# GLA chunk-pair output: block-diagonal score tiles, full-height intra matmuls and one PSUM bank per head

A Trainium2 kernel in Tile, reviewed for correctness before it was run.

## The reference

~~~python
import jax, jax.numpy as jnp
from jax import lax
import numpy as np
D_MODEL = 1024
BATCH = 1
SEQ = 512
DEPTH = 2
CHUNK = 64
N_MEM = 256
D_FF = 2816
NORM_EPS = 1e-6
RWKV_HEADS = 8
RWKV_HEAD_DIM = 64
RWKV_WIDTH = RWKV_HEADS * RWKV_HEAD_DIM
DECAY_LORA = 64
AAA_LORA = 64
MV_LORA = 32
GATE_LORA = 128
RWKV_LN_EPS = 64e-5
GLA_HEADS = 4
GLA_DK = 64
GLA_DV = 128
GLA_KW = GLA_HEADS * GLA_DK
GLA_VW = GLA_HEADS * GLA_DV
GLA_GATE_LORA = 16
GLA_TAU = 16.0
CONV_WIDTH = 4
XA_HEADS = 4
XA_HEAD_DIM = 128
XA_WIDTH = XA_HEADS * XA_HEAD_DIM
N_BRANCH = 3
BRANCH_WIDTH = 512
RWKV_COLS = 3 * RWKV_WIDTH + DECAY_LORA + AAA_LORA + GATE_LORA
GLA_QKV_COLS = 2 * GLA_KW + GLA_VW
GLA_COLS = GLA_QKV_COLS + GLA_GATE_LORA + GLA_VW
GATE_COLS = N_BRANCH * D_MODEL
W_IN_COLS = RWKV_COLS + GLA_COLS + XA_WIDTH + GATE_COLS
kernel_name = 'hybrid_rwkv7_gla_memattn_macaron'
def split_cols(t, sizes):
    idx = np.cumsum(sizes)[:-1].tolist()
    return jnp.split(t, idx, axis=-1)
def rmsnorm(x, g):
    xf = x.astype(jnp.float32)
    y = xf * lax.rsqrt(jnp.mean(xf * xf, axis=-1, keepdims=True) + NORM_EPS)
    return (y * g.astype(jnp.float32)).astype(x.dtype)
def shift_right(t):
    return jnp.pad(t, ((0, 0), (1, 0), (0, 0)))[:, :-1]
def causal_depthwise_conv(t, w):
    s = t.shape[1]
    tp = jnp.pad(t, ((0, 0), (CONV_WIDTH - 1, 0), (0, 0)))
    out = tp[:, 0:s] * w[0]
    for j in range(1, CONV_WIDTH):
        out = out + tp[:, j:j + s] * w[j]
    return out
def swiglu_ffn(h, w_in, w_out):
    gate, up = jnp.split(h @ w_in, 2, axis=-1)
    return (jax.nn.silu(gate) * up) @ w_out
def rwkv7_mixer(u, v_first, mu, w0, w2, a0, a2, g2, k_k, k_a, r_k, ln_w, ln_b, v_mix):
    b, s, _ = u.shape
    u = u + mu * (shift_right(u) - u)
    r, k, v, wl, al, gl = split_cols(u, (RWKV_WIDTH, RWKV_WIDTH, RWKV_WIDTH, DECAY_LORA, AAA_LORA, GATE_LORA))
    if v_mix is None:
        v_first = v
    else:
        v0, v1, v2 = v_mix
        v = v + (v_first - v) * jax.nn.sigmoid(v0 + (v @ v1) @ v2)
    w_log = -jax.nn.softplus(-(w0 + jnp.tanh(wl) @ w2)) - 0.5
    a = jax.nn.sigmoid(a0 + al @ a2)
    g = jax.nn.sigmoid(gl) @ g2
    hshape = (RWKV_HEADS, RWKV_HEAD_DIM)
    heads = lambda t: t.astype(jnp.float32).reshape(b, s, *hshape)
    r_h, v_h, a_h = heads(r), heads(v), heads(a)
    kk = heads(k) * k_k.astype(jnp.float32).reshape(hshape)
    kk = kk / jnp.maximum(jnp.linalg.norm(kk, axis=-1, keepdims=True), 1e-12)
    k_h = heads(k) * (1.0 + (a_h - 1.0) * k_a.astype(jnp.float32).reshape(hshape))
    decay = jnp.exp(-jnp.exp(heads(w_log)))
    def step(state, inp):
        r_t, w_t, k_t, v_t, kk_t, a_t = inp
        sa = jnp.einsum('bhvk,bhk->bhv', state, -kk_t)
        state = (state * w_t[:, :, None, :] + sa[..., None] * (kk_t * a_t)[:, :, None, :]
                 + v_t[..., None] * k_t[:, :, None, :])
        return state, jnp.einsum('bhvk,bhk->bhv', state, r_t)
    seq_first = lambda t: jnp.moveaxis(t, 1, 0)
    s0 = jnp.zeros((b, RWKV_HEADS, RWKV_HEAD_DIM, RWKV_HEAD_DIM), jnp.float32)
    _, y = lax.scan(step, s0, tuple(seq_first(t) for t in (r_h, decay, k_h, v_h, kk, a_h)))
    y = jnp.moveaxis(y, 0, 1)
    mean = jnp.mean(y, axis=-1, keepdims=True)
    var = jnp.mean(jnp.square(y - mean), axis=-1, keepdims=True)
    yn = (y - mean) * lax.rsqrt(var + RWKV_LN_EPS) * ln_w.astype(jnp.float32).reshape(hshape) \
        + ln_b.astype(jnp.float32).reshape(hshape)
    bonus = jnp.sum(r_h * k_h * r_k.astype(jnp.float32), axis=-1, keepdims=True) * v_h
    out = (yn + bonus).reshape(b, s, RWKV_WIDTH) * g.astype(jnp.float32)
    return out.astype(u.dtype), v_first
def gla_mixer(u, conv_w, a_up, a_bias, norm_w):
    b, s, _ = u.shape
    n_chunks = s // CHUNK
    qkv, al, go = split_cols(u, (GLA_QKV_COLS, GLA_GATE_LORA, GLA_VW))
    qkv = jax.nn.silu(causal_depthwise_conv(qkv, conv_w))
    q, k, v = split_cols(qkv, (GLA_KW, GLA_KW, GLA_VW))
    log_a = jax.nn.log_sigmoid((al @ a_up + a_bias).astype(jnp.float32)) / GLA_TAU
    chunks = lambda t, d: t.astype(jnp.float32).reshape(b, n_chunks, CHUNK, GLA_HEADS, d).transpose(0, 3, 1, 2, 4)
    q = chunks(q, GLA_DK) * (GLA_DK ** -0.5)
    k = chunks(k, GLA_DK)
    v = chunks(v, GLA_DV)
    gcum = jnp.cumsum(chunks(log_a, GLA_DK), axis=3)
    qg, kg = q * jnp.exp(gcum), k * jnp.exp(-gcum)
    qr, kr = q * jnp.exp(-gcum), k * jnp.exp(gcum)
    a_past = jnp.einsum('bhntd,bhnsd->bhnts', qg, kg)
    a_future = jnp.einsum('bhntd,bhnsd->bhnts', qr, kr)
    lower = jnp.tril(jnp.ones((CHUNK, CHUNK), dtype=bool))
    intra = jnp.einsum('bhnts,bhnse->bhnte', jnp.where(lower, a_past, a_future), v)
    g_last = gcum[:, :, :, -1:, :]
    kv_chunk = jnp.einsum('bhnsd,bhnse->bhnde', k * jnp.exp(g_last - gcum), v)
    decay_chunk = jnp.exp(g_last[:, :, :, 0, :])
    def step(state, inp):
        kv_c, dec_c = inp
        return state * dec_c[..., None] + kv_c, state
    s0 = jnp.zeros((b, GLA_HEADS, GLA_DK, GLA_DV), jnp.float32)
    _, s_prev = lax.scan(step, s0, (jnp.moveaxis(kv_chunk, 2, 0), jnp.moveaxis(decay_chunk, 2, 0)))
    inter = jnp.einsum('bhntd,bhnde->bhnte', qg, jnp.moveaxis(s_prev, 0, 2))
    o = (intra + inter).transpose(0, 2, 3, 1, 4).reshape(b, s, GLA_HEADS, GLA_DV)
    o = o * lax.rsqrt(jnp.mean(o * o, axis=-1, keepdims=True) + NORM_EPS) \
        * norm_w.astype(jnp.float32).reshape(GLA_HEADS, GLA_DV)
    out = o.reshape(b, s, GLA_VW) * jax.nn.silu(go.astype(jnp.float32))
    return out.astype(u.dtype)
def memory_attention(q, mem_n, w_kv):
    b, s, _ = q.shape
    m = mem_n.shape[1]
    k, v = jnp.split(mem_n @ w_kv, 2, axis=-1)
    q = q.reshape(b, s, XA_HEADS, XA_HEAD_DIM)
    k = k.reshape(b, m, XA_HEADS, XA_HEAD_DIM)
    v = v.reshape(b, m, XA_HEADS, XA_HEAD_DIM)
    scores = jnp.einsum('bshd,bmhd->bhsm', q, k).astype(jnp.float32) * (XA_HEAD_DIM ** -0.5)
    p = jax.nn.softmax(scores, axis=-1).astype(v.dtype)
    return jnp.einsum('bhsm,bmhd->bshd', p, v).reshape(b, s, XA_WIDTH)
def setup_inputs(seed: int = 0) -> dict:
    key = jax.random.key(seed)
    ks = iter(jax.random.split(key, 40))
    nrm = lambda shape, scale: scale * jax.random.normal(next(ks), shape, jnp.float32)
    gain = lambda shape: 1.0 + nrm(shape, 0.05)
    L = DEPTH
    return {
        'x': nrm((BATCH, SEQ, D_MODEL), 1.0),
        'mem': nrm((BATCH, N_MEM, D_MODEL), 1.0),
        'ffn1_norm': gain((L, D_MODEL)),
        'ffn1_w_in': nrm((L, D_MODEL, 2 * D_FF), D_MODEL ** -0.5),
        'ffn1_w_out': nrm((L, D_FF, D_MODEL), D_FF ** -0.5),
        'mix_norm': gain((L, D_MODEL)),
        'mem_norm': gain((L, D_MODEL)),
        'w_in': nrm((L, D_MODEL, W_IN_COLS), D_MODEL ** -0.5),
        'rwkv_mu': 0.5 + nrm((L, RWKV_COLS), 0.1),
        'rwkv_w0': -1.0 + nrm((L, RWKV_WIDTH), 0.5),
        'rwkv_w2': nrm((L, DECAY_LORA, RWKV_WIDTH), 0.5 * DECAY_LORA ** -0.5),
        'rwkv_a0': nrm((L, RWKV_WIDTH), 0.1),
        'rwkv_a2': nrm((L, AAA_LORA, RWKV_WIDTH), 0.5 * AAA_LORA ** -0.5),
        'rwkv_g2': nrm((L, GATE_LORA, RWKV_WIDTH), GATE_LORA ** -0.5),
        'rwkv_k_k': 0.85 + nrm((L, RWKV_WIDTH), 0.05),
        'rwkv_k_a': 1.0 + nrm((L, RWKV_WIDTH), 0.05),
        'rwkv_r_k': nrm((L, RWKV_HEADS, RWKV_HEAD_DIM), 0.1),
        'rwkv_ln_w': gain((L, RWKV_WIDTH)),
        'rwkv_ln_b': nrm((L, RWKV_WIDTH), 0.02),
        'rwkv_v0': nrm((L - 1, RWKV_WIDTH), 0.1),
        'rwkv_v1': nrm((L - 1, RWKV_WIDTH, MV_LORA), RWKV_WIDTH ** -0.5),
        'rwkv_v2': nrm((L - 1, MV_LORA, RWKV_WIDTH), 0.5 * MV_LORA ** -0.5),
        'gla_conv': nrm((L, CONV_WIDTH, GLA_QKV_COLS), CONV_WIDTH ** -0.5),
        'gla_a_up': nrm((L, GLA_GATE_LORA, GLA_KW), GLA_GATE_LORA ** -0.5),
        'gla_a_bias': 1.0 + nrm((L, GLA_KW), 0.5),
        'gla_norm': gain((L, GLA_VW)),
        'xa_w_kv': nrm((L, D_MODEL, 2 * XA_WIDTH), D_MODEL ** -0.5),
        'w_branch': nrm((L, N_BRANCH, BRANCH_WIDTH, D_MODEL), BRANCH_WIDTH ** -0.5),
        'w_out': nrm((L, D_MODEL, D_MODEL), D_MODEL ** -0.5),
        'ffn2_norm': gain((L, D_MODEL)),
        'ffn2_w_in': nrm((L, D_MODEL, 2 * D_FF), D_MODEL ** -0.5),
        'ffn2_w_out': nrm((L, D_FF, D_MODEL), D_FF ** -0.5),
        'final_norm': gain((D_MODEL,)),
    }
def reference(x, mem, ffn1_norm, ffn1_w_in, ffn1_w_out, mix_norm, mem_norm, w_in, rwkv_mu, rwkv_w0,
              rwkv_w2, rwkv_a0, rwkv_a2, rwkv_g2, rwkv_k_k, rwkv_k_a, rwkv_r_k, rwkv_ln_w, rwkv_ln_b,
              rwkv_v0, rwkv_v1, rwkv_v2, gla_conv, gla_a_up, gla_a_bias, gla_norm, xa_w_kv, w_branch,
              w_out, ffn2_norm, ffn2_w_in, ffn2_w_out, final_norm):
    b, s, d = x.shape
    v_first = None
    for l in range(DEPTH):
        x = x + 0.5 * swiglu_ffn(rmsnorm(x, ffn1_norm[l]), ffn1_w_in[l], ffn1_w_out[l])
        h = rmsnorm(x, mix_norm[l])
        u_rwkv, u_gla, u_xa, u_gate = split_cols(h @ w_in[l], (RWKV_COLS, GLA_COLS, XA_WIDTH, GATE_COLS))
        v_mix = None if l == 0 else (rwkv_v0[l - 1], rwkv_v1[l - 1], rwkv_v2[l - 1])
        y_rwkv, v_first = rwkv7_mixer(u_rwkv, v_first, rwkv_mu[l], rwkv_w0[l], rwkv_w2[l], rwkv_a0[l],
                                      rwkv_a2[l], rwkv_g2[l], rwkv_k_k[l], rwkv_k_a[l], rwkv_r_k[l],
                                      rwkv_ln_w[l], rwkv_ln_b[l], v_mix)
        y_gla = gla_mixer(u_gla, gla_conv[l], gla_a_up[l], gla_a_bias[l], gla_norm[l])
        y_xa = memory_attention(u_xa, rmsnorm(mem, mem_norm[l]), xa_w_kv[l])
        branches = jnp.stack([y_rwkv, y_gla, y_xa], axis=2)
        gates = jax.nn.sigmoid(u_gate.reshape(b, s, N_BRANCH, d))
        merged = jnp.einsum('bsjc,jcd,bsjd->bsd', branches, w_branch[l], gates)
        x = x + merged @ w_out[l]
        x = x + 0.5 * swiglu_ffn(rmsnorm(x, ffn2_norm[l]), ffn2_w_in[l], ffn2_w_out[l])
    return rmsnorm(x, final_norm)
_drawn_inputs = setup_inputs
def setup_inputs(seed=0):
    import zlib
    import numpy as np
    out = dict(_drawn_inputs(seed))
    spreads = {}
    factors = {'mem_norm': 8.0,
     'rwkv_a0': 2.936,
     'rwkv_k_k': 7.71,
     'rwkv_ln_w': 3.051,
     'rwkv_ln_b': 6.984,
     'rwkv_v0': 5.442,
     'gla_a_up': 3.874,
     'gla_norm': 2.692}
    for name, (base, spread) in spreads.items():
        noise = np.random.default_rng([zlib.crc32(name.encode()), seed]).standard_normal(out[name].shape)
        drawn = base * np.exp(spread * noise) if base else spread * noise
        out[name] = __import__('jax').numpy.asarray(drawn.astype(out[name].dtype))
    for name, factor in factors.items():
        out[name] = (out[name] * factor).astype(out[name].dtype)
    return out
~~~

## The kernel before

This version failed with a data race:

~~~text
PsumBankConflict: PSUM bank conflict (core 0): PE WRITE(ps_y_4868) and the earlier PE WRITE(ps_y_4868) both use PSUM bank 7, partitions 0-31, and nothing orders them: the earlier instruction is PE instruction #2722 and engine PE is only synchronized with PE instructions through #2718. PSUM collision: two Tensor Engine matmuls from different row tiles (stationary operands at SBUF partitions 0 and 64, tiling mode 64x128) write the same PSUM bank quadrant (partitions 0-127 and 0-127) without ordering. The PE array runs different row tiles of one tiling mode concurrently; on trn2 this is NRT error 1004 (PSUM_COLLISION) at 4 or more fp32 columns per matmul and silently wrong sums at 1-2 columns. Order the two with a semaphore wait, or put them on different banks. (neuron-cc's scheduler fences such pairs, in a pass concourse does not run; Tile serializes the accesses to each PSUM bank.)
Prior Instruction I-4954 :  PE Matmult out=[dt.float32@ps_y_4868_set+448:[[512, 128], [1, 64]]] in=[dt.float32@GT_4802_set+192:[[256, 64], [1, 64]], dt.float32@VT_4918_set+384:[[512, 64], [1, 128]]] start_tensor_calc=True stop_tensor_calc=False tile_size=(64, 128) tile_position=(0, 0) 
Current Instruction I-4964 :  PE Matmult wait:S[DVE_49]>=592 out=[dt.float32@ps_y_4868_set+320:[[512, 128], [1, 64]]] in=[dt.float32@qe_4656_set+32896:[[512, 64], [1, 64]], dt.float32@St_4951_set+57472:[[896, 64], [1, 128]]] start_tensor_calc=False stop_tensor_calc=True tile_size=(64, 128) tile_position=(64, 0) 
~~~

Parts that the change does not touch are left out, as marked.

~~~python
import math
from contextlib import ExitStack
import numpy as np
import concourse.bacc as bacc
import concourse.bass as bass
import concourse.tile as tile
from concourse import mybir
from concourse.bass_utils import run_bass_kernel_spmd
F32 = mybir.dt.float32
F32R = mybir.dt.float32r
I32 = mybir.dt.int32
AF = mybir.ActivationFunctionType
ALU = mybir.AluOpType
AX = mybir.AxisListType
PSUM = bass.MemoryType.PSUM
P = 128
T = 512
D = 1024
KD = 8
L = 2
NMEM = 256
NFB = 11
H = 256
NWHOLE = [[3, 2], [2, 2]]
EPS = 1e-6
LN_EPS = 64e-5
DECAY = math.exp(-0.5)
GQKV, GGO, XQ, GATE = 14, 22, 26, 30
NTILE = 54
COLS = {}
# ... lines 31 to 36 left out
NPAR = _n
CONST = {}
# ... lines 39 to 44 left out
NCONST = _n
NRW = CONST["reset"][0]
# ... lines 47 to 76 left out
class Tile:
# ... lines 78 to 81 left out
    def make(self):
        if self.real is None:
            self.real = self.pool.enter().tile(list(self.shape), self.dt, name=self.name, tag=self.tag, bufs=self.bufs)
# ... lines 85 to 109 left out
class View:
    def __init__(self, tile, dt, steps, rows, at):
        self.tile, self.dt, self.steps, self.rows, self.at = tile, dt, steps, rows, at
        self.flat = tile.pool.space is not None and tile.pool.space == bass.MemoryType.DRAM
# ... lines 114 to 173 left out
class Pool:
    def __init__(self, rec, name, bufs, space, ctx):
# ... lines 176 to 178 left out
        if ctx is not None:
            ctx.callback(self.close)
    def tile(self, shape, dt, name, tag, bufs=None, free=False):
        bufs = bufs or self.bufs
        t = Tile(self, shape, dt, name, tag, bufs)
# ... lines 184 to 197 left out
    def enter(self):
        if self.real is None:
            for p in self.under:
                p.enter()
            self.guard = self.rec.tc.tile_pool(name=self.name, bufs=self.bufs, reuse_waits="tile",
# ... lines 203 to 223 left out
class Recorder:
    ENGINES = ("tensor", "vector", "scalar", "gpsimd", "sync")
# ... lines 226 to 328 left out
    HOP, SLACK = 34, 60
# ... lines 330 to 338 left out
    HOLD = 600
# ... lines 340 to 498 left out
class Net:
# ... lines 500 to 522 left out
    def big(self):
        return self.psb.tile([P, T], F32, name="ps_b", tag="b")
    def small(self, tag="f"):
        return self.pss.tile([P, T], F32, name="ps_" + tag, tag=tag, bufs=2 if tag == "i" else 1, free=tag != "i")
    def setup(self):
        nc, I = self.nc, self.I
        self.pars = [self.const.tile([P, NPAR], F32, name=f"par{l}", tag=f"par{l}") for l in range(L)]
# ... lines 530 to 534 left out
        self.x = [self.keep.tile([P, T], F32, name=f"x{k}", tag=f"x{k}") for k in range(KD)]
        for k in range(KD):
            nc.sync.dma_start(out=self.x[k], in_=I["x"][k * P:(k + 1) * P, :])
        self.cst = self.const.tile([P, P], F32, name="cst", tag="cst")
# ... lines 539 to 541 left out
        self.eps = self.const.tile([P, 2], F32, name="eps", tag="eps")
        nc.vector.memset(self.eps[:, 0:1], EPS)
        nc.vector.memset(self.eps[:, 1:2], LN_EPS)
        self.one = self.const.tile([P, 1], F32, name="one", tag="one")
        nc.vector.memset(self.one, 1.0)
        self.sums = {}
        self.yd = self.dram.tile([3, P, T], F32, name="yd", tag="yd")
        self.yx = self.dram.tile([4, P, T], F32, name="yx", tag="yx")
        self.xd = self.dram.tile([KD, P, T], F32, name="xd", tag="xd")
        self.vd = [self.dram.tile([4, P, T], F32, name=f"vd{l}", tag=f"vd{l}") for l in range(L)]
    def layer_params(self, pool):
# ... lines 553 to 555 left out
        self.omu = self.const.tile([P, 14], F32, name="omu", tag="omu")
        nc.vector.tensor_scalar(self.omu, self.par[:, COLS["mu"]:COLS["mu"] + 14], -1.0, 1.0, ALU.mult, ALU.add)
        self.half = self.const.tile([P, 20], F32, name="half", tag="half")
        for o, name, n in ((0, "w0", 16), (16, "v0", 4)):
            nc.vector.tensor_scalar(self.half[:, o:o + n], self.par[:, COLS[name]:COLS[name] + n], 0.5, None, ALU.mult)
    def mix_params(self):
        nc, I, l = self.nc, self.I, self.l
        self.mxc = self.mx.tile([P, NCONST - 384 - NRW], F32, name="mxc", tag="mxc")
        nc.sync.dma_start(out=self.mxc, in_=I["cst"][:, NRW:NCONST - 384])
        c = self.gp.tile([P, 384], F32, name="mgla", tag="mgla")
        nc.sync.dma_start(out=c, in_=I["cst"][:, NCONST - 384:])
        self.mgla = c[:, 0:P]
        self.sums["ones"] = self.gp.tile([P, P], F32R, name="ones_r", tag="ones_r")
        nc.scalar.activation(self.sums["ones"], c[:, 128:256], AF.Copy)
        self.sums["blk"] = self.mx.tile([P, P], F32R, name="blk_r", tag="blk_r")
        nc.scalar.activation(self.sums["blk"], c[:, 256:], AF.Copy)
        self.aup = self.stacked_weights(self.gp, "aup", I["aup"][l], 256)
        if l > 0:
            self.v1 = self.gp.tile([P, 4, 32], F32, name="v1", tag="v1")
            nc.sync.dma_start(out=self.v1, in_=I["v1"][l - 1].rearrange("p (k c) -> p k c", k=4))
            self.v2 = self.stacked_weights(self.mx, "v2", I["v2"][l - 1], T)
        self.g2 = self.mx.tile([P, T], F32, name="g2", tag="g2")
        nc.sync.dma_start(out=self.g2, in_=I["g2"][l])
    def weight(self, src, kt, cols):
# ... lines 580 to 582 left out
        for l0 in range(0, kt, load):
            nl = min(load, kt - l0)
            raw = self.load(src, l0 * cols, (l0 + nl) * cols)
            for k0 in range(0, nl, step):
                n = min(step, nl - k0)
                hi = self.wp.tile([P, n * cols], F32R, name="whi", tag="whi", bufs=3)
                lo = self.wp.tile([P, n * cols], F32R, name="wlo", tag="wlo", bufs=3)
# ... lines 590 to 595 left out
    def load(self, src, c0, c1):
# ... lines 597 to 599 left out
        raw = self.wp.tile([P, c1 - c0], F32, name="wraw", tag="wraw", bufs=3)
# ... lines 601 to 623 left out
    def norm_in(self, name, pool):
        hi = self.keep.tile([P, KD, T], F32R, name="xhi", tag="xhi")
        lo = self.keep.tile([P, KD, T], F32R, name="xlo", tag="xlo")
# ... lines 627 to 630 left out
    def norm_mix(self, pool):
        nc = self.nc
        hi = self.keep.tile([P, KD, T], F32R, name="xhi", tag="xhi")
        lo = self.keep.tile([P, KD, T], F32R, name="xlo", tag="xlo")
        rs, _ = self.rstd(self.x, T, D, pool, copy=False)
        for k in range(KD):
            t = self.nrm.tile([P, T], F32, name="xn", tag="sq", bufs=2)
# ... lines 638 to 640 left out
    def sumsq(self, xs, n, pool):
        nc = self.nc
        tag, bufs = ("fm", 2) if pool.name == "ffn" else ("sqa", 1)
        acc = pool.tile([P, n], F32, name="sqa", tag=tag, bufs=bufs)
        for k, x in enumerate(xs):
# ... lines 646 to 648 left out
            sq = self.nrm.tile([P, n], F32, name="sq", tag="sq", bufs=2)
# ... lines 650 to 652 left out
    def rstd(self, xs, n, dim, pool, copy=True):
# ... lines 654 to 660 left out
        rt = self.nrm.tile([P, nt], F32, name="rt", tag="rt", bufs=2)
# ... lines 662 to 670 left out
        rs = pool.tile([P, n], F32, name="rs", tag="rs", bufs=1)
        nc.vector.tensor_copy(rs, ps[:, :n])
        return rs, rt
    def half_sums(self, pool, xs, norm):
        nc = self.nc
        sums = [[self.keep.tile([P, 2, 4, H], F32R, name="n12", tag=t) for t in ("yh", "yl")],
                [self.keep.tile([P, 1, 4, H], F32R, name="t3", tag=t) for t in ("kT", "vm")],
                [pool.tile([P, 1, 4, H], F32R, name="t4", tag=t, bufs=1) for t in ("t4h", "t4l")]]
        for q in range(4):
            h = pool.tile([P, 4, H], F32, name="fh", tag="fq", bufs=2)
            t = pool.tile([P, 4, H], F32, name="ts", tag="ts", bufs=2)
# ... lines 682 to 699 left out
    def piece(self, pool, r):
        self.turn += 1
        p, tags, n = (pool, ("fhi", "flo"), 2) if self.turn % 5 > 2 else (self.wp, ("whi", "wlo"), 3)
        hi, lo = (p.tile([P, T], F32R, name=t[1:], tag=t, bufs=n) for t in tags)
# ... lines 704 to 706 left out
    def part(self, ps, w, xs, first):
        nc = self.nc
        nc.kind = 1
        for q in range(4):
            for i, (a, b) in enumerate(((0, 0), (0, 1), (1, 0))):
                nc.tensor.matmul(ps, w[q][a], xs[q][b], start=first and q == 0 and i == 0, stop=q == 3 and i == 2,
                                 skip_group_check=True)
        nc.kind = 0
    def ffn(self, w_in, w_out, norm, aside=None, last=False):
        nc, l = self.nc, self.l
        with ExitStack() as ctx:
# ... lines 718 to 721 left out
            for b in range(2):
                mhi = pool.tile([P, NFB, T], F32R, name="mhi", tag="mhi", bufs=1)
                mlo = pool.tile([P, NFB, T], F32R, name="mlo", tag="mlo", bufs=1)
                def whole(j):
# ... lines 726 to 732 left out
                    t = pool.tile([P, T], F32, name="ft", tag="ft")
# ... lines 734 to 736 left out
                    m = pool.tile([P, T], F32, name="fm", tag="fm")
                    nc.vector.tensor_tensor(m, pp[1], t, ALU.mult)
                    self.split(mhi[:, j, :], mlo[:, j, :], m)
                def loads(j):
                    src = w_in[b, j]
                    a11 = pool.tile([P, T], F32, name="wa", tag="wa", bufs=3)
                    nc.sync.dma_start(out=a11, in_=src[:, :T])
                    d = self.load(src, T, 3 * T)
                    s = pool.tile([P, 2, T], F32, name="fs", tag="fs", bufs=3)
                    nc.sync.dma_start(out=s, in_=src[:, 3 * T:4 * T].unsqueeze(1).to_broadcast([P, 2, T]))
                    nc.gpsimd.dma_start(out=s, in_=src[:, 0:2 * T].rearrange("p (a t) -> p a t", a=2), accum_op=ALU.add)
                    q = pool.tile([P, 2, T], F32, name="fq", tag="fq", bufs=2)
                    nc.vector.tensor_tensor(q[:, 0, :], s[:, 1, :], a11, ALU.add)
                    nc.vector.tensor_tensor(q[:, 1, :], q[:, 0, :], d[:, T:], ALU.add)
                    return a11, d[:, :T], d[:, T:], s[:, 1, :], q[:, 0, :], s[:, 0, :], q[:, 1, :]
                def begin(j):
                    w = loads(j)
                    X, Y = self.big()[:, :H], self.small("i")[:, :H]
                    Z = self.small("fc"[j % 2])[:, :H]
# ... lines 756 to 758 left out
                    m = pool.tile([P, T], F32, name="fm", tag="fm")
                    nc.scalar.activation(m[:, H:], Z, AF.Copy)
                    return w, X, Y, Z, m
                def middle(j, w, X, Y, Z, m):
                    t = pool.tile([P, T], F32, name="ft", tag="ft")
                    self.part(Y, self.piece(pool, w[4]), ops["n2"], False)
                    nc.scalar.activation(t[:, H:], Y, AF.Copy)
                    self.part(X, self.piece(pool, w[2]), ops["b21"], False)
                    nc.vector.tensor_tensor(t[:, :H], X, rs[:, :H], ALU.mult)
                    self.part(Y, self.piece(pool, w[5]), ops["t3"], False)
                    nc.vector.tensor_tensor(m[:, H:], Y, m[:, H:], ALU.add)
                    return t
                def end(j, w, X, Y, Z, m, t):
                    self.part(Z, self.piece(pool, w[6]), ops["b22"], False)
                    nc.vector.tensor_tensor(t[:, H:], Z, t[:, H:], ALU.add)
                    nc.vector.tensor_tensor(t[:, H:], t[:, H:], rs[:, H:], ALU.mult)
                    self.part(Y, self.piece(pool, w[1]), ops["t4"], False)
                    nc.scalar.activation(t, t, AF.Silu)
                    nc.vector.tensor_tensor(t, t, rs, ALU.mult)
                    nc.vector.scalar_tensor_tensor(m[:, :H], Y, -1.0, t[:, :H], ALU.mult, ALU.mult)
                    nc.vector.scalar_tensor_tensor(m[:, H:], m[:, H:], -1.0, t[:, H:], ALU.mult, ALU.mult)
                    self.split(mhi[:, j, :], mlo[:, j, :], m)
                js = list(range(NFB))
                if b == 0:
                    for j in range(NWHOLE[l][norm == "ffn2_norm"]):
                        whole(js.pop(0))
                    ops = self.half_sums(pool, xs, norm)
                st = begin(js[0])
                for i, j in enumerate(js):
                    t = middle(j, *st)
                    nxt = begin(js[i + 1]) if i + 1 < len(js) else None
                    end(j, *st, t)
                    st = nxt
                if aside is not None and b == 0:
                    aside(pool)
                if b == 1 and last:
                    self.root = self.nrm.tile([P, 4], F32, name="rt", tag="rt", bufs=2)
# ... lines 796 to 803 left out
    def product(self, w, xs, ps=None):
        ps = self.big() if ps is None else ps
        for k, (a, b) in enumerate(zip(w, xs)):
            self.mm3(ps, a, b, k == 0, k == len(w) - 1)
        return ps
    def proj(self, i):
        return self.product(self.weight(self.I["w_main"][self.l, i], KD, P), self.h)
    def shifted(self, i, out):
        nc = self.nc
        ps = self.proj(i)
        nc.gpsimd.memset(out[:, 0:1], 0.0)
        nc.scalar.activation(out[:, 1:T], ps[:, 0:T - 1], AF.Copy, scale=self.pcol("mu", i))
        nc.vector.scalar_tensor_tensor(out, ps, self.omu[:, i:i + 1], out, ALU.mult, ALU.add)
    def rwkv_lora(self):
        nc = self.nc
        nc.part = "lora"
        x = self.lr.tile([P, T], F32, name="wlal", tag="ush", bufs=2)
        self.shifted(12, x)
        up, dn = slice(0, 64), slice(64, 128)
        nc.scalar.activation(x[up], x[up], AF.Tanh)
        self.wlal = [self.lr.tile([P, T], F32R, name=n, tag=n, bufs=1) for n in ("wl", "al")]
# ... lines 825 to 827 left out
        self.wz = [self.mx.tile([P, 2, P], F32R, name=n, tag=n, bufs=1) for n in ("wzh", "wzl")]
        nc.gpsimd.memset(self.wz[1].bitcast(F32), 0.0)
        if self.l > 0:
            ps = self.psy.tile([P, T], F32, name="ps_y", tag="y", free=True)
        for q in range(4):
            v = self.lr.tile([P, T], F32, name="v", tag="v", bufs=2)
# ... lines 834 to 839 left out
        self.sgl = self.lr.tile([P, T], F32, name="sgl", tag="sgl", bufs=1)
        self.shifted(13, self.sgl)
        nc.scalar.activation(self.sgl, self.sgl, AF.Sigmoid)
    def rwkv_rkv(self, hp):
        nc = self.nc
        nc.part = "rkv"
        raw = self.mx.tile([P, 2, P], F32, name="wz", tag="wz", bufs=1)
# ... lines 847 to 849 left out
        for i in range(2):
            r = slice(64 * i, 64 * i + 64)
            nc.vector.tensor_tensor(wz[1][r, i, :], raw[r, i, :], wz[0][r, i, :].bitcast(F32), ALU.subtract)
        v = self.lr.tile([P, T], F32, name="v", tag="v", bufs=2)
        nc.sync.dma_start(out=v, in_=self.vd[self.l][hp])
        if self.l > 0:
            vf = self.lr.tile([P, T], F32, name="vf", tag="ush", bufs=2)
# ... lines 857 to 859 left out
            sg = self.lr.tile([P, T], F32, name="vsg", tag="ush", bufs=2)
# ... lines 861 to 864 left out
        k = self.lr.tile([P, T], F32, name="rk_k", tag="rk_k", bufs=1)
        self.shifted(4 + hp, k)
        r = self.lr.tile([P, T], F32, name="rk_r", tag="rk_r", bufs=1)
        self.shifted(hp, r)
        return wz, r, k, v
    def rwkv_zeros(self):
        self.rwc = self.rw.tile([P, NRW - P], F32, name="rwc", tag="rwc")
        self.nc.sync.dma_start(out=self.rwc, in_=self.I["cst"][:, P:NRW])
        two = lambda name, *w: [self.rw.tile([P, *w], F32, name=f"{name}{i}", tag=f"{name}{i}") for i in range(2)]
# ... lines 874 to 876 left out
        for t in (*self.abd, *self.qs, *self.S):
            self.nc.gpsimd.memset(t, 0.0)
    def t256(self, name, bufs=1):
        return self.rw.tile([P, 256], F32, name=name, tag=name, bufs=bufs)
    def rwkv_gates(self, hp, hf, wz, r, k, v):
        nc, t1 = self.nc, self.t256
        nc.part = "gates"
        N = 256
        cs = slice(hf * N, (hf + 1) * N)
        if hf == 0:
            self.kk = self.rw.tile([P, T], F32, name="kk", tag="kk", bufs=1)
            nc.scalar.activation(self.kk, k, AF.Copy, scale=self.pcol("k_k", hp))
            sq = self.lr.tile([P, T], F32, name="ksq", tag="ush", bufs=2)
            nc.scalar.activation(sq, self.kk, AF.Square)
            psn = self.small("i")
            hi = self.lr.tile([P, T], F32R, name="khi", tag="khi", bufs=1)
            lo = self.lr.tile([P, T], F32R, name="klo", tag="ush", bufs=2)
            self.total(psn, "blk", hi, lo, sq)
            self.nrm_k = self.lr.tile([P, T], F32, name="knrm", tag="ush", bufs=2)
# ... lines 896 to 905 left out
        G = t1("G")
# ... lines 907 to 917 left out
    def rwkv_first(self, hp, hf, r, k, v, kk, kh, a, G):
        nc, rw, t1 = self.nc, self.rw, self.t256
        nc.part = "first"
        N = 256
        ch = lambda a: a.rearrange("p (c t) -> p c t", c=4)
        E = rw.tile([P, 4, 65], F32, name="E", tag="E", bufs=2)
        nc.gpsimd.memset(E[:, :, 0:1], 1.0)
        nc.scalar.activation(E[:, :, 1:65], ch(G), AF.Exp, scale=-DECAY)
        nc.scalar.activation(G, G, AF.Exp, scale=DECAY)
        VU = rw.tile([P, 4, P], F32, name="VU", tag="VU", bufs=2)
        VUp = VU.rearrange("p (c e) t -> p c e t", c=2)
        psv = self.small("i")[:, :N].rearrange("p (c t) -> p c t", c=2)
        for q in range(2):
            nc.tensor.transpose(psv[:, q], v[:, q * P:(q + 1) * P], self.c("ident"))
        nc.gpsimd.memset(VUp[64:128, :, 0, :], 0.0)
        nc.gpsimd.memset(VUp[0:64, :, 1, :], 0.0)
        nc.scalar.activation(VUp[0:64, :, 0, :], psv[0:64], AF.Copy)
        nc.scalar.activation(VUp[64:128, :, 1, :], psv[64:128], AF.Copy)
        AR = rw.tile([P, 4, P], F32, name="AR", tag="AR", bufs=2)
        ARa, ARr = (AR.rearrange("p c (h t) -> p (c h) t", h=2).rearrange("p (q e) t -> p q e t", e=4)[:, :, sl, :]
                    for sl in (slice(1, 3), slice(0, 4, 3)))
        ch2 = lambda a: a.rearrange("p (c e t) -> p c e t", c=2, e=2)
        E2 = E.rearrange("p (c e) t -> p c e t", e=2)
        turn = lambda q: q.rearrange("p (e g t) -> p e g t", e=2, g=16)[:, :, ::-1, :]
        g4 = lambda q: q.rearrange("p e (g t) -> p e g t", g=16)
        flat2 = lambda q: q.rearrange("p e t -> p (e t)")
        nc.vector.tensor_tensor(ARa[:, 0], ch2(kk)[:, 0], E2[:, 0, :, 0:64], ALU.mult)
        nc.vector.tensor_tensor(turn(flat2(ARa[:, 1])), g4(ch2(kk)[:, 1]), g4(E2[:, 1, :, 0:64]), ALU.mult)
        nc.vector.tensor_tensor(ARr, ch2(r), E2[:, :, :, 1:65], ALU.mult)
        KB = rw.tile([P, 2, 4, 64], F32, name="KB", tag="KB", bufs=1)
        pr = lambda q: q.rearrange("p (c e t) -> p c e t", c=2, e=2)
        for e in range(2):
            nc.vector.tensor_tensor(KB[:, :, 3 * e, :], pr(kh)[:, :, e, :], pr(G)[:, :, e, :], ALU.mult)
# ... lines 951 to 955 left out
        MA = rw.tile([P, 2, 4, 64], F32, name="MA", tag="MA", bufs=2)
        GR = rw.tile([P, 2, 4, 64], F32, name="GR", tag="GR", bufs=2)
        pss = [self.small("i") for _ in range(2)]
        nc.tiles = 2
        for c in range(4):
            for j in range(2):
                js = slice(j * 64, j * 64 + 64)
                nc.tensor.matmul(pss[j][:, c * P:(c + 1) * P], KBc[js, c, :], AR[js, c, :], start=True, stop=True)
        nc.tiles = 1
        def masked(out, sl, name):
            for j in range(2):
                psc = pss[j].rearrange("p (q e t) -> p q e t", q=2, e=4)
                nc.vector.tensor_tensor(out[:, j].rearrange("p (q e) t -> p q e t", q=2), psc[:, :, sl, :],
                                        self.c(name).rearrange("p (q e t) -> p q e t", q=2, e=2), ALU.mult)
        masked(MA, slice(1, 3), "ma")
        MAp = MA.rearrange("p j (c e) t -> p j c e t", e=2)
        by = lambda q: q.rearrange("p (c j) t -> p j c t", j=2)
        Z = rw.tile([P, 4, 64], F32, name="Z", tag="Z", bufs=2)
        A4 = rw.tile([P, 4, 64], F32, name="A4", tag="A4", bufs=1)
        AB = self.abd[self.nab % 2]
        self.nab += 1
        halves = ((slice(64, 128), MAp[64:128, :, :, 0, :]), (slice(0, 64), MAp[0:64, :, :, 1, :]))
        for rows, ab in halves:
            nc.vector.tensor_tensor(by(A4[rows]), ab,
                                    self.c("in4")[rows].unsqueeze(1).unsqueeze(1).to_broadcast([64, 2, 2, 64]), ALU.mult)
        masked(GR, slice(0, 4, 3), "mr")
        for rows, ab in halves:
            nc.vector.tensor_tensor(AB[rows, :, rows], ab[:, :, 0], ab[:, :, 1], ALU.add)
        nc.vector.tensor_tensor(Z, A4, self.c("eye").unsqueeze(1).to_broadcast([P, 4, 64]), ALU.add)
# ... lines 985 to 988 left out
        for c in range(4):
            ur = slice(64, 128) if c % 2 == 0 else slice(0, 64)
            for j in range(2):
                o = (c // 2) * P + j * 64
# ... lines 993 to 1001 left out
        t4 = rw.tile([P, 128], F32, name="t4", tag="t4", bufs=1).rearrange("p (b t) -> p b t", t=2)
# ... lines 1003 to 1011 left out
        KBT = rw.tile([P, 4, P], F32, name="KBT", tag="KBT", bufs=2)
        nc.scalar.activation(KBT, ps.rearrange("p (c t) -> p c t", c=4), AF.Copy)
        ps = self.small("i")[:, :N]
        hl = self.lr.tile([P, T], F32R, name="khi", tag="khi", bufs=1)
# ... lines 1016 to 1020 left out
    def rwkv_inverse(self, Z, AB):
        nc, rw = self.nc, self.rw
        nc.part = "inverse"
        flat = lambda q: q.rearrange("p u t -> p (u t)")
        for b in (4, 8, 16, 32):
            X = rw.tile([P, 4, 64], F32, name="X", tag="X", bufs=1)
# ... lines 1027 to 1032 left out
            W = rw.tile([P, 2, P], F32, name="W", tag="W", bufs=1)
# ... lines 1034 to 1043 left out
    def rwkv_second(self, hp, hf, E, AR, VU, u0, GR, Z, KBT, bv):
        nc, rw, t1 = self.nc, self.rw, self.t256
        nc.part = "second"
        N = 256
        cs = slice(hf * N, (hf + 1) * N)
        y = t1("y", 2)
        for c in range(4):
            g = hf * 4 + c
            p, par = c // 2, c % 2
            ur, yr = (slice(64, 128), slice(0, 64)) if par == 0 else (slice(0, 64), slice(64, 128))
            pc = slice(p * P, p * P + P)
            S, Sn = self.S[g % 2], self.S[(g + 1) % 2]
            qs = self.qs[par]
            if g == 0:
                nc.vector.tensor_copy(qs[ur, :], u0[ur, pc])
                nc.gpsimd.memset(y[yr, pc], 0.0)
            else:
                psq = self.psy.tile([P, T], F32, name="ps_y", tag="y", free=True)
# ... lines 1062 to 1068 left out
            if g < 7:
                pst = self.small("f")
                nc.tensor.matmul(pst[:, :P], KBT[:, c, :], VU[:, c, :], start=True, stop=True)
                for j in range(2):
                    js = slice(j * 64, j * 64 + 64)
                    if g == 0:
                        nc.vector.tensor_copy(Sn[js, js], pst[js, js])
                    else:
                        nc.vector.scalar_tensor_tensor(Sn[js, js], S[js, js], E[js, c, 64:65], pst[js, js],
                                                       ALU.mult, ALU.add)
        psy = self.psy.tile([P, T], F32, name="ps_y", tag="y", free=True)[:, :N]
        nc.tiles = 2
        for p in range(2):
            for j in range(2):
                for par in range(2):
                    c, o = 2 * p + par, (2 * p + j) * 64
                    nc.tensor.matmul(psy[par * 64:par * 64 + 64, o:o + 64], GR[:, j, c, :], VU[:, c, j * 64:j * 64 + 64],
                                     start=True, stop=True)
        nc.tiles = 1
        nc.vector.tensor_tensor(y, psy, y, ALU.add)
        return y, bv
    def rwkv_out(self, hp, hf, y, bv):
        nc, rw, t1 = self.nc, self.rw, self.t256
        nc.part = "out"
        N = 256
        cs = slice(hf * N, (hf + 1) * N)
        hc = slice(hp * P, (hp + 1) * P)
        y4 = y.rearrange("p (h t) -> p h t", h=4)
        st = rw.tile([P, 4], F32, name="st", tag="st", bufs=2)
# ... lines 1098 to 1102 left out
        st = rw.tile([P, 4], F32, name="st", tag="st", bufs=2)
        nc.vector.reduce_sum(st, sq.rearrange("p (h t) -> p h t", h=4), AX.X)
        nc.vector.tensor_scalar(st, st, 1.0 / 64, LN_EPS, ALU.mult, ALU.add)
        rt, tt = (rw.tile([P, 4], F32, name=n, tag=n, bufs=1) for n in ("rt", "tt"))
# ... lines 1107 to 1119 left out
        if hp == 3:
            if hf == 0:
                self.y3 = self.lr.tile([P, T], F32, name="y3", tag="v", bufs=2)
# ... lines 1123 to 1146 left out
    def xa_proj(self, pool, mh, ml):
        nc, I = self.nc, self.I
        mh, ml = (a.rearrange("p a b -> p (a b)").rearrange("p (k m) -> p k m", k=KD) for a in (mh, ml))
        for k in range(KD):
            mt = self.nrm.tile([P, NMEM], F32, name="mt", tag="sq", bufs=2)
            nc.sync.dma_start(out=mt, in_=I["mem"][k * P:(k + 1) * P, :])
            self.split(mh[:, k, :], ml[:, k, :], mt, self.pcol("mem_norm", k))
        kT = pool.tile([P, 4, NMEM], F32, name="kT", tag="kT", bufs=1)
# ... lines 1155 to 1160 left out
        vm = pool.tile([P, 2, T], F32, name="vm", tag="vm", bufs=1)
        ps = [self.big() for _ in range(2)]
        for q in range(4):
            w = self.weight(I["w_v"][self.l, q], 2, T)
            for kk in range(2):
                k = 2 * q + kk
                for t in range(2):
                    ts = slice(t * P, (t + 1) * P)
                    self.mm3(ps[t], (mh[:, k, ts], ml[:, k, ts]), w[kk], k == 0, k == KD - 1)
        for t in range(2):
            nc.scalar.activation(vm[:, t, :], ps[t], AF.Copy, scale=self.rsmt[:, t:t + 1])
        return kT, vm
    def xa_query(self, pool, j):
        ps = self.proj(XQ + j)
        q = pool.tile([P, T], F32, name="xq", tag="xq", bufs=2)
        self.nc.scalar.activation(q, ps, AF.Copy)
        return q
    def xa_head(self, pool, j, q, kT, vm):
# ... lines 1179 to 1181 left out
        for hh in range(2):
# ... lines 1183 to 1186 left out
            mx = pool.tile([P, 4], F32, name="mx", tag="mx", bufs=1)
            nc.vector.reduce_max(mx[:, 0:2], ps.rearrange("p (a b) -> p a b", a=2), AX.X)
            nc.vector.tensor_scalar(mx[:, 0:2], mx[:, 0:2], -sc, None, ALU.mult)
            pr = pool.tile([P, 2, NMEM], F32, name="pr", tag="pr", bufs=1)
# ... lines 1191 to 1201 left out
            pt = pool.tile([P, 2, 256], F32, name="pt", tag="pr", bufs=1)
# ... lines 1203 to 1208 left out
    def gla_conv(self, pool, i, out):
# ... lines 1210 to 1212 left out
        a = pool.tile([P, T], F32, name="gc", tag="gc", bufs=2)
# ... lines 1214 to 1218 left out
    def gla_al(self, pool):
# ... lines 1220 to 1222 left out
        w = self.wp.tile([P, KD, 32], F32R, name="whi", tag="whi", bufs=3)
# ... lines 1224 to 1226 left out
        nc.kind = 1
        for k, (hi, lo) in enumerate(self.h):
            nc.tensor.matmul(ps[0:32, :], w[:, k, :], hi, start=k == 0, stop=k == KD - 1, skip_group_check=True)
            nc.tensor.matmul(ps[0:16, :], w[:, k, 0:16], lo, start=False, stop=k == KD - 1, skip_group_check=True)
        nc.kind = 0
        return self.stacked(pool, "al", ps[0:32, :])
    def stacked(self, pool, name, src):
        nc = self.nc
        r = pool.tile([96, T], F32R, name=name, tag=name, bufs=1)
# ... lines 1236 to 1239 left out
    def stacked_weights(self, pool, name, src, n):
        nc = self.nc
        raw = self.gp.tile([96, n], F32, name=name + "_f", tag=name + "_f", bufs=1)
        nc.sync.dma_start(out=raw, in_=src)
        r = pool.tile([96, n], F32R, name=name, tag=name, bufs=1)
# ... lines 1245 to 1247 left out
    def gla_decay(self, pool, hp, al):
# ... lines 1249 to 1252 left out
        z = pool.tile([P, T], F32, name="gz", tag="gz", bufs=1)
        nc.scalar.activation(z, ps, AF.Identity, bias=self.pcol("a_bias", hp))
        e = pool.tile([P, T], F32, name="gE", tag="gE", bufs=1)
# ... lines 1256 to 1259 left out
        f = pool.tile([P, T], F32, name="gF", tag="gF", bufs=1)
# ... lines 1261 to 1264 left out
    def gla_pair(self, pool, hp, al, yh, yl, between):
        nc = self.nc
        nc.part = "gla"
        t = lambda name, bufs=1: pool.tile([P, T], F32, name=name, tag=name, bufs=bufs)
        E, F = self.gla_decay(pool, hp, al)
# ... lines 1270 to 1273 left out
        self.gla_conv(pool, 2 + hp, k)
        qe, qr, kg, kr = t("qe"), t("qr"), t("kg"), t("kr")
        nc.vector.scalar_tensor_tensor(qe, q, 0.125, E, ALU.mult, ALU.mult)
        nc.vector.scalar_tensor_tensor(qr, q, 0.125, F, ALU.mult, ALU.mult)
        nc.vector.tensor_tensor(kg, k, F, ALU.mult)
# ... lines 1279 to 1283 left out
        ps = self.small("i")
        for p in range(4):
            nc.tensor.transpose(ps[:, p * P:(p + 1) * P], kh[:, p * P:(p + 1) * P], self.c("ident"))
        KT = pool.tile([P, 4, P], F32, name="KT", tag="KT", bufs=1)
        nc.scalar.activation(KT, ps.rearrange("p (a b) -> p a b", a=4), AF.Copy)
        halves = [slice(j * 64, j * 64 + 64) for j in range(2)]
        VT, GT = [], []
        pss = [self.small("i") for _ in range(2)]
        nc.tiles = 4
        for p in range(4):
            for i, (a, b) in enumerate(((kg, qe), (kr, qr))):
                for par, ts in enumerate(halves):
                    tk = slice((2 * p + par) * 64, (2 * p + par + 1) * 64)
                    for j, js in enumerate(halves):
                        nc.tensor.matmul(pss[j][ts, (4 * i + p) * 64:(4 * i + p + 1) * 64], a[js, tk], b[js, tk],
                                         start=True, stop=True)
        nc.tiles = 1
        for j in range(2):
            pf = pool.tile([P, 2, 4, 64], F32, name="pf", tag="pf", bufs=1)
            nc.vector.tensor_tensor(pf, pss[j].rearrange("p (i a t) -> p i a t", i=2, a=4),
                                    self.mgla.rearrange("p (i t) -> p i t", i=2).unsqueeze(2).to_broadcast([P, 2, 4, 64]),
                                    ALU.mult)
            gt = pool.tile([P, 4, 64], F32, name="GT", tag="GT", bufs=2)
            nc.vector.tensor_tensor(gt, pf[:, 0], pf[:, 1], ALU.add)
            GT.append(gt)
        for j in range(2):
            js = slice(j * 64, j * 64 + 64)
            v = t("gk", 2)
            self.gla_conv(pool, 4 + 2 * hp + j, v)
            ps = self.small("i")
            for p in range(4):
                nc.tensor.transpose(ps[:, p * P:(p + 1) * P], v[:, p * P:(p + 1) * P], self.c("ident"))
            vt = pool.tile([P, 4, P], F32, name="VT", tag="VT", bufs=2)
            nc.scalar.activation(vt, ps.rearrange("p (a b) -> p a b", a=4), AF.Copy)
            VT.append(vt)
        kv = [self.small("c"), self.small("f")]
        nc.tiles = 4
        for p in range(4):
            for par in range(2):
                ts = slice(par * 64, par * 64 + 64)
                for j in range(2):
                    js = slice(j * 64, j * 64 + 64)
                    nc.tensor.matmul(kv[par][js, p * P:(p + 1) * P], KT[ts, p, js], VT[j][ts, p, :], start=True, stop=True)
        nc.tiles = 1
        St = pool.tile([P, 7, P], F32, name="St", tag="St", bufs=1)
        for n in range(7):
            src = kv[n % 2][:, (n // 2) * P:(n // 2 + 1) * P]
            if n == 0:
                nc.vector.tensor_copy(St[:, 0, :], src)
            else:
                nc.vector.scalar_tensor_tensor(St[:, n, :], St[:, n - 1, :], Ec[:, n, 63:64], src, ALU.mult, ALU.add)
        gate = []
        for j in range(2):
            s = self.mx.tile([P, T], F32, name="gs", tag="gs", bufs=2)
            nc.scalar.activation(s, self.proj(GGO + 2 * hp + j), AF.Silu)
            gate.append(s)
        yb = [self.psy.tile([P, T], F32, name="ps_y", tag="y", free=True), self.small("c")]
        at = lambda j, n: yb[n % 2][:, (4 * j + n // 2) * 64:(4 * j + n // 2 + 1) * 64]
        nc.tiles = 2
        for j in range(2):
            for n in range(8):
                ts = halves[n % 2]
                nc.tensor.matmul(at(j, n), VT[j][ts, n // 2, :], GT[j][ts, n // 2, :], start=True, stop=n == 0,
                                 skip_group_check=True)
        for ns in ((1, 2), (2, 1), (3, 4), (4, 3), (5, 6), (6, 5), (7, 7)):
            for j, n in enumerate(ns):
                js = halves[j]
                nc.tensor.matmul(at(j, n), St[js, n - 1, :], qe[js, n * 64:(n + 1) * 64], start=False, stop=True,
                                 skip_group_check=True)
        nc.tiles = 1
        for j in range(2):
            h = 2 * hp + j
            o = pool.tile([P, T], F32, name="go", tag="go", bufs=1)
            for par in range(2):
                nc.scalar.activation(o.rearrange("p (a e t) -> p a e t", a=4, e=2)[:, :, par, :],
                                     yb[par][:, j * H:(j + 1) * H].rearrange("p (a t) -> p a t", a=4), AF.Copy)
            sq = t("gc", 2)
            nc.scalar.activation(sq, o, AF.Square)
            ps = self.small("i")
            hi, lo = (q.tile([P, T], F32R, name=n, tag=n, bufs=1) for q, n in ((self.lr, "khi"), (pool, "glo")))
            self.total(ps, "ones", hi, lo, sq)
            sd = t("gc", 2)
# ... lines 1366 to 1376 left out
    def branch(self, j, m, yh, yl, first, s=None):
        nc = self.nc
        if s is None:
            s = self.gate(j, m, self.mx.tile([P, T], F32, name="gs", tag="gs", bufs=2))
# ... lines 1381 to 1386 left out
    def mix(self):
        nc, I, l = self.nc, self.I, self.l
        with ExitStack() as octx:
# ... lines 1390 to 1392 left out
            def ybuf():
                return (self.keep.tile([P, 4, T], F32R, name="yh", tag="yh"),
                        self.keep.tile([P, 4, T], F32R, name="yl", tag="yl"))
# ... lines 1396 to 1398 left out
            def restore(src, last=None):
                yh, yl = ybuf()
                for q in range(4):
                    if q == 3 and last is not None:
                        y = last
                    else:
                        y = self.nrm.tile([P, T], F32, name="yr", tag="sq", bufs=2)
# ... lines 1406 to 1408 left out
            with ExitStack() as ctx:
                self.lr = self.pool("lr", 1, ctx)
                xp = self.pool("xa", 1, ctx)
                def head(j):
                    self.xa_head(xp, j, self.xa_query(xp, j), kT, vm)
                with ExitStack() as c2:
                    gp = self.gp = self.pool("gla", 1, c2)
                    self.mix_params()
                    yh, yl = ybuf()
                    al = self.gla_al(gp)
                    self.gla_pair(gp, 0, al, yh, yl, lambda: (head(0), head(1)))
                    self.gla_pair(gp, 1, al, yh, yl, self.rwkv_lora)
                    rkv = self.rwkv_rkv(0)
                self.rw = self.pool("rw", 1, ctx)
                self.rwkv_zeros()
                two = []
                def second_branch(m):
                    if m == 0:
                        two.extend(restore(self.yx))
                    self.branch(2, m, *two, False)
                part = lambda f, *a: lambda: f(*a)
                fill = [part(head, 2)] + [part(self.branch, 1, m, yh, yl, True) for m in range(4)] + [part(head, 3)]
                fill += [part(self.branch, 1, m, yh, yl, True) for m in range(4, KD)]
                fill += [part(second_branch, m) for m in range(KD)]
                self.rwkv_fill(rkv, fill)
                eg = [self.keep.tile([P, 4 * NMEM], F32, name="early", tag=n) for n in ("kT", "vm")]
                eg = [e[:, i * T:(i + 1) * T] for e in eg for i in range(2)]
                eg += [self.mx.tile([P, T], F32, name="early", tag=f"eg{i}", bufs=1) for i in range(2)]
                gates = [self.gate(0, m, g) for m, g in enumerate(eg)]
                yh, yl = restore(self.yd, self.y3)
            self.mg = self.pool("mg", 1, octx)
            mhi = self.mg.tile([P, KD, T], F32R, name="mghi", tag="mghi")
            mlo = self.mg.tile([P, KD, T], F32R, name="mglo", tag="mglo")
            for m in range(KD):
                self.branch(0, m, yh, yl, False, gates[m] if m < len(gates) else None)
                self.split(mhi[:, m, :], mlo[:, m, :], self.x[m], 0.5)
            for m in range(KD):
                old = self.nrm.tile([P, T], F32, name="xold", tag="sq", bufs=2)
# ... lines 1447 to 1452 left out
    def mem_norm(self, pool):
        nc, I = self.nc, self.I
        mt = [pool.tile([P, 4, NMEM], F32, name="m", tag="fq", bufs=2) for _ in range(2)]
        mt = [t[:, k, :] for t in mt for k in range(4)]
        for k in range(KD):
            nc.sync.dma_start(out=mt[k], in_=I["mem"][k * P:(k + 1) * P, :])
        rs, rt = self.rstd(mt, NMEM, D, pool, copy=False)
        self.rsm = self.const.tile([P, NMEM], F32, name="rsm", tag="rsm")
        nc.vector.tensor_copy(self.rsm, rs)
        self.rsmt = self.const.tile([P, 2], F32, name="rsmt", tag="rsmt")
        nc.vector.tensor_copy(self.rsmt, rt)
    def finish(self, out):
        nc = self.nc
        acc, sq = (self.keep.tile([P, T], F32, name="sqa", tag=t) for t in ("kT", "vm"))
# ... lines 1467 to 1472 left out
        ps = self.small()
        for i, a in enumerate((acc, sq)):
            for t in range(4):
                nc.tensor.matmul(ps[:, t:t + 1], a[:, t * P:(t + 1) * P], self.one, start=i == t == 0,
                                 stop=i == 1 and t == 3, skip_group_check=True)
        nc.scalar.activation(rt, ps[:, 0:4], AF.Sqrt, bias=self.eps[:, 0:1], scale=1.0 / D)
        nc.vector.reciprocal(rt, rt)
# ... lines 1480 to 1486 left out
    def run(self, out):
        self.setup()
        for l in range(L):
            self.par = self.pars[l]
            self.l = l
            self.ffn(self.I["ffn1_in"][l], self.I["ffn1_out"][l], "ffn1_norm", self.layer_params)
# ... lines 1493 to 1495 left out
def pack(a):
    f = lambda v: np.ascontiguousarray(v, dtype=np.float32)
    ch = lambda v: v.reshape(-1, P).T
    r = {"x": f(a["x"][0].T), "mem": f(a["mem"][0].T), "cst": constants()}
    for n in ("ffn1", "ffn2"):
# ... lines 1501 to 1515 left out
    wz = np.zeros((L, 4, 2, 64, 2, P), np.float32)
    for i, n in enumerate(("rwkv_w2", "rwkv_a2")):
        wz[:, :, :, :, i, :] = a[n].reshape(L, 64, 4, P).transpose(0, 2, 1, 3)[:, :, None]
    r["wz"] = f(wz.reshape(L, 4, P, 2, P))
# ... lines 1520 to 1522 left out
    r["v2"] = f(np.concatenate([a["rwkv_v2"]] * 3, axis=1))
    par = np.zeros((L, P, NPAR), np.float32)
    for l in range(L):
        def put(name, v):
            v = ch(np.asarray(v, np.float32).reshape(-1))
            par[l][:, COLS[name]:COLS[name] + v.shape[1]] = v
        for n in ("ffn1_norm", "mix_norm", "mem_norm", "ffn2_norm", "gla_norm"):
            put(n, a[n][l])
# ... lines 1531 to 1536 left out
        put("final_norm", a["final_norm"])
    r["par"] = par
    return r
def build(shapes):
    nc = bacc.Bacc("TRN2", target_bir_lowering=False, num_devices=1)
    ins = {n: nc.dram_tensor(f"in_{n}_dram", s, F32, kind="ExternalInput").ap() for n, s in shapes.items()}
    out = nc.dram_tensor("out_0_dram", (D, T), F32, kind="ExternalOutput").ap()
# ... lines 1544 to 1557 left out
~~~

## The change

The intra-chunk product of each GLA head now contracts over 128 tokens at once. The scores of two neighbouring chunks sit as two diagonal blocks of a persistent, zeroed `GT` tile. Each head gets its own PSUM bank, so the 64-row inter-chunk matmuls of the two heads run as two row tiles that never write the same bank. Evacuation becomes one contiguous ScalarE copy per head.

~~~diff
--- before.py
+++ after.py
@@ -1286,9 +1286,9 @@
             nc.tensor.transpose(ps[:, p * P:(p + 1) * P], kh[:, p * P:(p + 1) * P], self.c("ident"))
         KT = pool.tile([P, 4, P], F32, name="KT", tag="KT", bufs=1)
         nc.scalar.activation(KT, ps.rearrange("p (a b) -> p a b", a=4), AF.Copy)
         halves = [slice(j * 64, j * 64 + 64) for j in range(2)]
-        VT, GT = [], []
+        VT, GT = [], self.GT
         pss = [self.small("i") for _ in range(2)]
         nc.tiles = 4
         for p in range(4):
             for i, (a, b) in enumerate(((kg, qe), (kr, qr))):
@@ -1302,11 +1302,10 @@
             pf = pool.tile([P, 2, 4, 64], F32, name="pf", tag="pf", bufs=1)
             nc.vector.tensor_tensor(pf, pss[j].rearrange("p (i a t) -> p i a t", i=2, a=4),
                                     self.mgla.rearrange("p (i t) -> p i t", i=2).unsqueeze(2).to_broadcast([P, 2, 4, 64]),
                                     ALU.mult)
-            gt = pool.tile([P, 4, 64], F32, name="GT", tag="GT", bufs=2)
-            nc.vector.tensor_tensor(gt, pf[:, 0], pf[:, 1], ALU.add)
-            GT.append(gt)
+            for ts in halves:
+                nc.vector.tensor_tensor(GT[j][ts, :, ts], pf[ts, 0], pf[ts, 1], ALU.add)
         for j in range(2):
             js = slice(j * 64, j * 64 + 64)
             v = t("gk", 2)
             self.gla_conv(pool, 4 + 2 * hp + j, v)
@@ -1337,27 +1336,22 @@
             s = self.mx.tile([P, T], F32, name="gs", tag="gs", bufs=2)
             nc.scalar.activation(s, self.proj(GGO + 2 * hp + j), AF.Silu)
             gate.append(s)
         yb = [self.psy.tile([P, T], F32, name="ps_y", tag="y", free=True), self.small("c")]
-        at = lambda j, n: yb[n % 2][:, (4 * j + n // 2) * 64:(4 * j + n // 2 + 1) * 64]
+        for j in range(2):
+            for p in range(4):
+                nc.tensor.matmul(yb[j][:, p * P:(p + 1) * P], VT[j][:, p, :], GT[j][:, p, :], start=True, stop=False,
+                                 skip_group_check=True)
         nc.tiles = 2
-        for j in range(2):
-            for n in range(8):
-                ts = halves[n % 2]
-                nc.tensor.matmul(at(j, n), VT[j][ts, n // 2, :], GT[j][ts, n // 2, :], start=True, stop=n == 0,
-                                 skip_group_check=True)
-        for ns in ((1, 2), (2, 1), (3, 4), (4, 3), (5, 6), (6, 5), (7, 7)):
-            for j, n in enumerate(ns):
-                js = halves[j]
-                nc.tensor.matmul(at(j, n), St[js, n - 1, :], qe[js, n * 64:(n + 1) * 64], start=False, stop=True,
-                                 skip_group_check=True)
+        for n in range(1, 8):
+            tk = slice(n * 64, n * 64 + 64)
+            for j, js in enumerate(halves):
+                nc.tensor.matmul(yb[j][:, tk], St[js, n - 1, :], qe[js, tk], start=False, stop=True, skip_group_check=True)
         nc.tiles = 1
         for j in range(2):
             h = 2 * hp + j
             o = pool.tile([P, T], F32, name="go", tag="go", bufs=1)
-            for par in range(2):
-                nc.scalar.activation(o.rearrange("p (a e t) -> p a e t", a=4, e=2)[:, :, par, :],
-                                     yb[par][:, j * H:(j + 1) * H].rearrange("p (a t) -> p a t", a=4), AF.Copy)
+            nc.scalar.activation(o, yb[j], AF.Copy)
             sq = t("gc", 2)
             nc.scalar.activation(sq, o, AF.Square)
             ps = self.small("i")
             hi, lo = (q.tile([P, T], F32R, name=n, tag=n, bufs=1) for q, n in ((self.lr, "khi"), (pool, "glo")))
@@ -1413,8 +1407,11 @@
                     self.xa_head(xp, j, self.xa_query(xp, j), kT, vm)
                 with ExitStack() as c2:
                     gp = self.gp = self.pool("gla", 1, c2)
                     self.mix_params()
+                    self.GT = [gp.tile([P, 4, P], F32, name=f"GT{i}", tag=f"GT{i}", bufs=1) for i in range(2)]
+                    for g in self.GT:
+                        nc.gpsimd.memset(g, 0.0)
                     yh, yl = ybuf()
                     al = self.gla_al(gp)
                     self.gla_pair(gp, 0, al, yh, yl, lambda: (head(0), head(1)))
                     self.gla_pair(gp, 1, al, yh, yl, self.rwkv_lora)
~~~

## The check

The check is the build for the chip, then a run in the instruction-level simulator with its race detector on. The run must end, and the outputs must be finite and agree with the reference within bounds. The ways it can end:

A. it passes
B. a data race: two accesses to the same memory (SBUF, PSUM or DRAM) that nothing orders, a PSUM bank conflict among them
C. a semaphore race: a wait that different increments can meet, or an increment or clear that is not ordered with a wait and can change what the wait sees
D. deadlock or hang: instructions wait on each other for ever, whether the build finds the cycle, the simulator stops, or the run times out
E. NaN or inf turns up in an output or on the way
F. wrong values: finite, but they differ from the reference by more than the check allows
G. a read of memory that was never written or still holds another tile's data, or an access out of bounds
H. the build refuses the kernel: no space, an operand or instruction that the hardware rules do not allow, or a check of the builder such as low-precision accumulation
I. the chip stops the program with an error

## The review, before the run

**Row-tile collision (the earlier failure).** The inter matmul reads `St[js, n - 1, :]` and writes `yb[j][:, tk]`. Row tile 0 therefore writes only the `ps_y` bank, and row tile 64 writes only the `small("c")` bank. The intra matmuls use all 128 rows, which is another tiling mode. The reported conflict concerned row tiles of one mode, so it is closed. The score matmuls (`pss[j]`, row tile j) and `kv[par]` (row tile par) already follow the same rule.

**Accumulation bits in `yb[j]` (least trusted).** Four matmuls per bank are issued with `start=True, stop=False`, for p = 0..3 at columns 0, 128, 256 and 384. Only afterwards do the inter matmuls add with `start=False`. The Trainium skill's PSUM page says that a starting matmul clears the written-bits of the whole 2 KiB bank on the quadrants it writes, not just those of its own columns. Each `yb[j]` is exactly one bank: 512 fp32 columns, with M = 128 covering all four quadrants.

Trace for one head:
- p=0 sets the bits of columns 0–127.
- p=1 clears the bank and sets 128–255.
- p=2 clears it and sets 256–383.
- p=3 clears it and sets 384–511.
- Inter n=1..5 writes columns 64–383, where every bit is clear. Each overwrites and drops the intra sum.
- Inter n=6 and n=7 write columns 384–511, where the bits are set, and add correctly.
- Chunk 0 has no inter term and stays correct.

Five of eight chunks therefore keep only the inter-chunk part. This holds for both heads, both pairs and both layers. `skip_group_check=True` silences the check that could object to several open groups in one bank.

The old trace shows that the flags reach the machine as written. The matmul at `ps_y+448` carried `start_tensor_calc=True` although it was not the bank's first. It came before the accumulating matmul at `+320`. The earlier version had the same pattern, but the race stopped it before any values were compared.

`finish` supports the bank-wide rule. It uses `start=i == t == 0` for four separate columns, so columns 1–3 rely on the first start clearing the bits of the whole bank. If a start cleared only its own columns, `finish` would be exposed to stale bits instead.

The lost term is the whole same-chunk contribution. The per-head normalisation does not restore it, and it flows through `branch` into the residual. The error is far above rounding, and all numbers stay finite.

**Block-diagonal layout.** `GT[j][ts, :, ts]` takes `pf[ts, 0] + pf[ts, 1]`, giving [64, 4, 64] on each diagonal block. `VT[j][:, p, :]` has the same 128 tokens on its partitions. The product has features on partitions and tokens p·128..p·128+127 on columns, which matches `tk` and the contiguous copy into `o`. Safe.

**Uninitialised off-diagonal blocks.** Both `GT` tiles are zeroed by `nc.gpsimd.memset(g, 0.0)` before the first pair. The second pair rewrites only the diagonal blocks. Safe.

**Reuse of `GT` across pairs.** Pair 1's VectorE writes must follow pair 0's PE reads of the same tile. These are tracked tile accesses, and so is the memset before the first write. Safe.

**VectorE operands.** Both `pf` inputs and the output start at the same partition, 0 or 64. Safe.

**Slots and deadlock.** `GT0` and `GT1` are each allocated once per layer. The order of `ps_y` and `small("c")` is unchanged. Safe.

**SBUF space.** `GT` grows from 2 × 1 KiB to 2 × 2 KiB per partition, a rise of 2 KiB. The mix phase looks crowded (about 70 KiB in `keep`, plus `wp`, `mx`, `lr`, `xa` and `gla`). The hidden lines do not allow an exact sum, so a refused build stays possible.

**Numerics.** Everything stays fp32, and the added zero products are exact. No new overflow path appears.

Chances: A 11%, B 4%, C 1%, D 2%, E 1%, F 72%, G 1%, H 7%, I 1%.

Forecast: F.

## The result

The version gave wrong values.

~~~text
output 0 (1, 512, 1024): relative error 3.058e-01 (under 2e-2 is asked for); farthest at (0, 223, 212): 0.27833133935928345 for -2.923954725265503
~~~

## The repair

A later version passed the same check. Against the failing version:

~~~diff
--- before.py
+++ after.py
@@ -1333,19 +1333,19 @@
                 nc.vector.scalar_tensor_tensor(St[:, n, :], St[:, n - 1, :], Ec[:, n, 63:64], src, ALU.mult, ALU.add)
         gate = []
         for j in range(2):
             s = self.mx.tile([P, T], F32, name="gs", tag="gs", bufs=2)
             nc.scalar.activation(s, self.proj(GGO + 2 * hp + j), AF.Silu)
             gate.append(s)
         yb = [self.psy.tile([P, T], F32, name="ps_y", tag="y", free=True), self.small("c")]
         for j in range(2):
             for p in range(4):
-                nc.tensor.matmul(yb[j][:, p * P:(p + 1) * P], VT[j][:, p, :], GT[j][:, p, :], start=True, stop=False,
+                nc.tensor.matmul(yb[j][:, p * P:(p + 1) * P], VT[j][:, p, :], GT[j][:, p, :], start=p == 0, stop=False,
                                  skip_group_check=True)
         nc.tiles = 2
         for n in range(1, 8):
             tk = slice(n * 64, n * 64 + 64)
             for j, js in enumerate(halves):
                 nc.tensor.matmul(yb[j][:, tk], St[js, n - 1, :], qe[js, tk], start=False, stop=True, skip_group_check=True)
         nc.tiles = 1
         for j in range(2):
             h = 2 * hp + j
~~~

## Why

**The fault.** The line at issue is the intra matmul, `nc.tensor.matmul(yb[j][:, p * P:(p + 1) * P], VT[j][:, p, :], GT[j][:, p, :], start=True, stop=False,`, inside `for p in range(4)`. All four trips write one PSUM bank: `yb[j]` is [128, 512] fp32, which is 2 KiB per partition. The output has 128 partitions, so every trip touches all four quadrants. The Trainium skill, on its page "PSUM — Partial Sum Buffer", says that a starting matmul clears the written-bits over the whole bank on the quadrants it writes. The data stays in place. A later matmul without the start flag adds where the bit is set and overwrites where it is clear.

**Order of events for one head:**
- p=0 writes columns 0–127 and sets their bits.
- p=1, p=2 and p=3 each clear the bank's bits, then write and set their own 128 columns.
- After p=3, all four products are still in the bank, but only columns 384–511 have their bits set.
- The inter matmuls `nc.tensor.matmul(yb[j][:, tk], St[js, n - 1, :], qe[js, tk], start=False, stop=True, skip_group_check=True)` follow, for n = 1..7.
- n = 1..5 cover columns 64–383, find clear bits and overwrite. The intra-chunk term of those chunks is lost.
- n = 6 and 7 cover columns 384–511, find set bits and add.
- Chunk 0 has no inter matmul, so its columns 0–63 keep the intra data.

Five of eight chunks thus carry only the inter-chunk term, for both heads of both `gla_pair` calls in both layers. Every number is finite, so the only report is the comparison: relative error 3.058e-01 against 2e-2. The farthest element is at token 223, in chunk 3, one of the overwritten chunks. That fits, but it is not proof by itself, because later stages and a second layer mix the errors.

**The repair.** One argument changes: `start=True` becomes `start=p == 0`. The p=0 matmul now clears the bank once. The p=1..3 matmuls find clear bits in their own columns, overwrite there and set the bits. All 512 columns then have set bits, and every inter matmul adds. No other line differs, and the later version passed the same check, so this line decides the matter. It is a cure: the sum becomes the one the reference writes as `intra + inter`, and the repair silences no check.

**What is not the cause.** The block-diagonal `GT`, its memset, the one-bank-per-head split and the single copy `nc.scalar.activation(o, yb[j], AF.Copy)` all remain in the passing version. The split, together with the full-height intra matmuls, does remove the row-tile conflict reported earlier: this run reached the comparison of values.

The earlier version had the same weakness, with `start=True` on eight intra matmuls per bank before the accumulating ones. Its run ended on the bank conflict, so its values were never compared. That they would have been wrong is a reading of its code, not run.

**Not settled.** No intermediate values of `yb[j]` are shown. How much of the 0.3058 arises in each layer or pair is unknown.

## On a chip

Yes, it would do harm: the chip would return wrong finite numbers with no error, because a second start in a bank and quadrant clears the first group's bits and the next accumulating matmul overwrites its sum. This rests on the Trainium skill's page "PSUM — Partial Sum Buffer", which reports that behaviour as measured on trn2; this kernel itself was not run on a chip.

## The review in hindsight

The review was right in both cause and letter. The step that decided it was to compare the size of the cleared region with the size of the tile: "Each `yb[j]` is exactly one bank: 512 fp32 columns, with M = 128 covering all four quadrants." From there it followed the bits through p=0..3 and found that n=1..5 overwrite while n=6 and n=7 add.

Two further steps supported it. It used the earlier tool trace, where the matmul at `ps_y_4868_set+448` shows `start_tensor_calc=True`, as evidence that the flags arrive as written. It also set the loop against `finish`, where `start=i == t == 0` starts a bank once for several columns, the same form the repair takes.

It gave no estimate of the size of the error beyond "far above rounding". The run supplied that figure.

## What to carry to other kernels

When several column blocks of one PSUM bank are filled first and accumulated into afterwards, count the start flags per bank and quadrant, not per column block. Check that no matmul but the first issued in each bank and quadrant starts; a later one in other columns of the same quadrants finds clear bits there and overwrites by itself. Several starts in different columns lose no sum while no later matmul is meant to add in that bank, so look hardest at a change that issues all the first terms before the second ones. After a race is fixed, check the values afresh, since the stopped run compared none.
